# Convolution pipeline placed by an explicit step table over the projection phase, with its frequency product moved to PSUM

A Trainium2 kernel in Tile, reviewed for correctness before it was run.

## The reference

~~~python
import math
import jax, jax.numpy as jnp
from jax import lax
import numpy as np
D_MODEL = 1024
BATCH = 1
SEQ = 2048
DEPTH = 1
GRID_W = 64
CTX_LEN = 256
MIX_DIM = D_MODEL
ATT_DIM = MIX_DIM // 2
CONV_DIM = MIX_DIM - ATT_DIM
HEAD_DIM = 64
N_HEADS = ATT_DIM // HEAD_DIM
NA_ROWS = 8
NA_COLS = 16
CONV_WIDTH = 31
D_FF = 4 * D_MODEL
IN_PROJ_DIM = 3 * ATT_DIM + 2 * CONV_DIM
N_MOD = 6
ROPE_BASE = 10000.0
EPS = 1e-6
kernel_name = 'hymba_na_conformer_dit_block'
def rms_norm(x, g):
    xf = x.astype(jnp.float32)
    y = xf * lax.rsqrt(jnp.mean(xf * xf, axis=-1, keepdims=True) + EPS)
    return (y * g.astype(jnp.float32)).astype(x.dtype)
def modulate(h, shift, scale):
    return h * (1 + scale) + shift
def split_heads(t):
    b, l, _ = t.shape
    return t.reshape(b, l, N_HEADS, HEAD_DIM)
def split_proj(p):
    q = split_heads(p[..., :ATT_DIM])
    k = split_heads(p[..., ATT_DIM:2 * ATT_DIM])
    v = split_heads(p[..., 2 * ATT_DIM:3 * ATT_DIM])
    u = p[..., 3 * ATT_DIM:]
    return q, k, v, u
def rope_half(xh, pos):
    n_pairs = xh.shape[-1] // 2
    inv_freq = ROPE_BASE ** (-jnp.arange(n_pairs, dtype=jnp.float32) / n_pairs)
    ang = pos.astype(jnp.float32)[:, None] * inv_freq[None, :]
    cos = jnp.cos(ang)[None, :, None, :]
    sin = jnp.sin(ang)[None, :, None, :]
    x1 = xh[..., :n_pairs].astype(jnp.float32)
    x2 = xh[..., n_pairs:].astype(jnp.float32)
    return jnp.concatenate([x1 * cos - x2 * sin, x2 * cos + x1 * sin], axis=-1).astype(xh.dtype)
def axial_rope(x, row_pos, col_pos):
    half = HEAD_DIM // 2
    return jnp.concatenate([rope_half(x[..., :half], row_pos),
                            rope_half(x[..., half:], col_pos)], axis=-1)
def conformer_conv(u, kernel, bias, ln_g, ln_b):
    a, b = jnp.split(u, 2, axis=-1)
    h = a * jax.nn.sigmoid(b)
    pad = CONV_WIDTH // 2
    h = lax.conv_general_dilated(h, kernel[:, None, :].astype(h.dtype), window_strides=(1,),
                                 padding=[(pad, pad)], dimension_numbers=('NWC', 'WIO', 'NWC'),
                                 feature_group_count=CONV_DIM) + bias
    hf = h.astype(jnp.float32)
    mu = jnp.mean(hf, axis=-1, keepdims=True)
    var = jnp.mean(jnp.square(hf - mu), axis=-1, keepdims=True)
    hn = (hf - mu) * lax.rsqrt(var + EPS) * ln_g + ln_b
    return jax.nn.silu(hn).astype(u.dtype)
def sq_relu_mlp(h, w1, w2):
    return jnp.square(jax.nn.relu(h @ w1)) @ w2
def context_attention(q, k, v):
    b, lc = q.shape[0], q.shape[1]
    s = jnp.einsum('bqhd,bkhd->bhqk', q, k).astype(jnp.float32) * HEAD_DIM ** -0.5
    p = jax.nn.softmax(s, axis=-1).astype(v.dtype)
    o = jnp.einsum('bhqk,bkhd->bqhd', p, v)
    return o.reshape(b, lc, ATT_DIM)
def neighbourhood_attention(q_rot, q, k_rot, v, k_ctx, v_ctx, rpb):
    b, l, h, dh = q.shape
    rows = l // GRID_W
    kr = min(NA_ROWS, rows)
    scale = dh ** -0.5
    q_rot_g = q_rot.reshape(b, rows, GRID_W, h, dh).transpose(1, 0, 2, 3, 4)
    q_g = q.reshape(b, rows, GRID_W, h, dh).transpose(1, 0, 2, 3, 4)
    k_g = k_rot.reshape(b, rows, GRID_W, h, dh)
    v_g = v.reshape(b, rows, GRID_W, h, dh)
    row_start = np.clip(np.arange(rows) - kr // 2, 0, rows - kr).astype(np.int32)
    col_start = np.clip(np.arange(GRID_W) - NA_COLS // 2, 0, GRID_W - NA_COLS)
    col_idx = (col_start[:, None] + np.arange(NA_COLS)[None, :]).astype(np.int32)
    col_off = (col_idx - np.arange(GRID_W)[:, None] + (NA_COLS - 1)).astype(np.int32)
    rpb_cols = rpb[:, :, col_off]
    def one_row(args):
        qr_rot, qr, r, rs = args
        k_rows = lax.dynamic_slice_in_dim(k_g, rs, kr, axis=1)
        v_rows = lax.dynamic_slice_in_dim(v_g, rs, kr, axis=1)
        kw = k_rows[:, :, col_idx]
        vw = v_rows[:, :, col_idx]
        row_off = rs + jnp.arange(kr) - r + (NA_ROWS - 1)
        bias = rpb_cols[:, row_off].transpose(0, 2, 1, 3)
        s_win = jnp.einsum('bqhd,biqjhd->bhqij', qr_rot, kw).astype(jnp.float32) * scale
        s_win = (s_win + bias.astype(jnp.float32)[None]).reshape(b, h, GRID_W, kr * NA_COLS)
        s_ctx = jnp.einsum('bqhd,bchd->bhqc', qr, k_ctx).astype(jnp.float32) * scale
        p = jax.nn.softmax(jnp.concatenate([s_win, s_ctx], axis=-1), axis=-1).astype(v.dtype)
        p_win = p[..., :kr * NA_COLS].reshape(b, h, GRID_W, kr, NA_COLS)
        p_ctx = p[..., kr * NA_COLS:]
        return (jnp.einsum('bhqij,biqjhd->bqhd', p_win, vw)
                + jnp.einsum('bhqc,bchd->bqhd', p_ctx, v_ctx))
    out = lax.map(one_row, (q_rot_g, q_g, jnp.arange(rows, dtype=jnp.int32), jnp.asarray(row_start)))
    return out.transpose(1, 0, 2, 3, 4).reshape(b, l, h * dh)
def setup_inputs(seed: int = 0) -> dict:
    key = jax.random.key(seed)
    ks = jax.random.split(key, 18)
    n = jax.random.normal
    return {
        'x': n(ks[0], (BATCH, SEQ, D_MODEL), jnp.float32),
        'c': n(ks[1], (BATCH, D_MODEL), jnp.float32),
        'ctx': n(ks[2], (BATCH, CTX_LEN, D_MODEL), jnp.float32),
        'c_ctx': n(ks[3], (D_MODEL,), jnp.float32),
        'w_ada': n(ks[4], (DEPTH, D_MODEL, N_MOD * D_MODEL), jnp.float32) * (0.5 * D_MODEL ** -0.5),
        'b_ada': 0.02 * n(ks[5], (DEPTH, N_MOD * D_MODEL), jnp.float32),
        'norm1_g': 1.0 + 0.02 * n(ks[6], (DEPTH, D_MODEL), jnp.float32),
        'norm2_g': 1.0 + 0.02 * n(ks[7], (DEPTH, D_MODEL), jnp.float32),
        'w_in': n(ks[8], (DEPTH, D_MODEL, IN_PROJ_DIM), jnp.float32) * D_MODEL ** -0.5,
        'dw_kernel': n(ks[9], (DEPTH, CONV_WIDTH, CONV_DIM), jnp.float32) * CONV_WIDTH ** -0.5,
        'dw_bias': 0.02 * n(ks[10], (DEPTH, CONV_DIM), jnp.float32),
        'conv_ln_g': 1.0 + 0.02 * n(ks[11], (DEPTH, CONV_DIM), jnp.float32),
        'conv_ln_b': 0.02 * n(ks[12], (DEPTH, CONV_DIM), jnp.float32),
        'rpb': 0.5 * n(ks[13], (DEPTH, N_HEADS, 2 * NA_ROWS - 1, 2 * NA_COLS - 1), jnp.float32),
        'w_out': n(ks[14], (DEPTH, MIX_DIM, D_MODEL), jnp.float32) * MIX_DIM ** -0.5,
        'w_mlp1': n(ks[15], (DEPTH, D_MODEL, D_FF), jnp.float32) * D_MODEL ** -0.5,
        'w_mlp2': n(ks[16], (DEPTH, D_FF, D_MODEL), jnp.float32) * D_FF ** -0.5,
        'final_g': 1.0 + 0.02 * n(ks[17], (D_MODEL,), jnp.float32),
    }
def reference(x, c, ctx, c_ctx, w_ada, b_ada, norm1_g, norm2_g, w_in, dw_kernel, dw_bias,
              conv_ln_g, conv_ln_b, rpb, w_out, w_mlp1, w_mlp2, final_g):
    l = x.shape[1]
    t = jnp.arange(l, dtype=jnp.int32)
    row_pos = t // GRID_W
    col_pos = t % GRID_W
    silu_c = jax.nn.silu(c)
    silu_cc = jax.nn.silu(c_ctx)[None]
    for i in range(DEPTH):
        last = i == DEPTH - 1
        mod_x = (silu_c @ w_ada[i] + b_ada[i])[:, None, :]
        mod_c = (silu_cc @ w_ada[i] + b_ada[i])[:, None, :]
        sh1, sc1, g1, sh2, sc2, g2 = jnp.split(mod_x, N_MOD, axis=-1)
        csh1, csc1, cg1, csh2, csc2, cg2 = jnp.split(mod_c, N_MOD, axis=-1)
        hx = modulate(rms_norm(x, norm1_g[i]), sh1, sc1)
        hc = modulate(rms_norm(ctx, norm1_g[i]), csh1, csc1)
        qx, kx, vx, ux = split_proj(hx @ w_in[i])
        if last:
            kvc = hc @ w_in[i][:, ATT_DIM:3 * ATT_DIM]
            kc, vc = split_heads(kvc[..., :ATT_DIM]), split_heads(kvc[..., ATT_DIM:])
        else:
            qc, kc, vc, uc = split_proj(hc @ w_in[i])
        qx_rot = axial_rope(qx, row_pos, col_pos)
        kx_rot = axial_rope(kx, row_pos, col_pos)
        attn_x = neighbourhood_attention(qx_rot, qx, kx_rot, vx, kc, vc, rpb[i])
        conv_x = conformer_conv(ux, dw_kernel[i], dw_bias[i], conv_ln_g[i], conv_ln_b[i])
        x_new = x + g1 * (jnp.concatenate([attn_x, conv_x], axis=-1) @ w_out[i])
        hx2 = modulate(rms_norm(x_new, norm2_g[i]), sh2, sc2)
        x_new = x_new + g2 * sq_relu_mlp(hx2, w_mlp1[i], w_mlp2[i])
        if not last:
            attn_c = context_attention(qc, kc, vc)
            conv_c = conformer_conv(uc, dw_kernel[i], dw_bias[i], conv_ln_g[i], conv_ln_b[i])
            ctx = ctx + cg1 * (jnp.concatenate([attn_c, conv_c], axis=-1) @ w_out[i])
            hc2 = modulate(rms_norm(ctx, norm2_g[i]), csh2, csc2)
            ctx = ctx + cg2 * sq_relu_mlp(hc2, w_mlp1[i], w_mlp2[i])
        x = x_new
    return rms_norm(x, final_g)
_drawn_inputs = setup_inputs
def setup_inputs(seed=0):
    import zlib
    import numpy as np
    out = dict(_drawn_inputs(seed))
    spreads = {}
    factors = {'ctx': 3.104,
     'norm1_g': 8.0,
     'norm2_g': 15.718,
     'dw_bias': 24.769,
     'conv_ln_g': 36.202,
     'conv_ln_b': 39.105,
     'rpb': 7.564,
     'final_g': 22.438}
    for name, (base, spread) in spreads.items():
        noise = np.random.default_rng([zlib.crc32(name.encode()), seed]).standard_normal(out[name].shape)
        drawn = base * np.exp(spread * noise) if base else spread * noise
        out[name] = __import__('jax').numpy.asarray(drawn.astype(out[name].dtype))
    for name, factor in factors.items():
        out[name] = (out[name] * factor).astype(out[name].dtype)
    return out
~~~

## The kernel before

This version passed the check below.

Parts that the change does not touch are left out, as marked.

~~~python
from collections import deque
from contextlib import ExitStack
import numpy as np
import concourse.bass as bass
import concourse.tile as tile
from concourse import mybir
from concourse.masks import make_identity
from concourse._compat import with_exitstack
F32 = mybir.dt.float32
F32R = mybir.dt.float32r
BF16 = mybir.dt.bfloat16
AF = mybir.ActivationFunctionType
ALU = mybir.AluOpType
PSUM = bass.MemoryType.PSUM
DRAM = bass.MemoryType.DRAM
P = 128
D = 1024
S = 2048
CTX = 256
ROWS, W = 32, 64
HD = 64
FF = 4096
CW = 31
PAD = CW // 2
NKR, NKC = 8, 16
NEG = -1e30
EPS = 1e-6
KD = D // P
TB = 4
BLK = 1024
NB = S // BLK
CL = P - CW + 1
NCB = -(-S // CL)
HR = CL * (NCB - 1) + P
@with_exitstack
def hybrid_layer(ctx: ExitStack, tc: tile.TileContext, a: dict, out: bass.AP):
    nc = tc.nc
    TE, VE, SE, GE, SY = nc.tensor, nc.vector, nc.scalar, nc.gpsimd, nc.sync
    const = ctx.enter_context(tc.tile_pool(name="const", bufs=1))
    ring = ctx.enter_context(tc.tile_pool(name="ring", bufs=1))
    ps = ctx.enter_context(tc.tile_pool(name="ps", bufs=1, space=PSUM))
    dr = ctx.enter_context(tc.tile_pool(name="dr", bufs=1, space=DRAM))
    pall = ps.tile([P, 4096], F32, name="pall")
    free_ps = deque(range(4))
    def psA(name, hold=None):
        i = free_ps.popleft()
        (free_ps if hold is None else hold).append(i)
        return pall[:, i * 1024:(i + 1) * 1024]
    def raw(name, dt=F32):
        return ring.tile([P, 1024], dt, tag="R", bufs=4, name=name)
    def wtile(name):
        return ring.tile([P, 1024], F32R, tag="W", bufs=8, name=name)
    n_t = [0]
    def ttile(name, pool=None):
# ... lines 55 to 57 left out
        return pool.tile([P, 4096], F32R, tag="T", bufs=2, name=name)
    def gtile(shape, dt, name):
        return ring.tile(shape, dt, tag="G", bufs=4, name=name)
# ... lines 61 to 75 left out
    q_d = dr.tile([4, 2, 2, P, S], F32, name="q_d")
    k_d = dr.tile([4, P, S + CTX], F32, name="k_d")
    VW = ROWS * 40
    v_d = dr.tile([2 * VW + CTX, 2 * 512], F32, name="v_d")
    at_d = dr.tile([4, 2, P, S], F32, name="at_d")
    cv_d = dr.tile([4, P, S], F32, name="cv_d")
    h_d = dr.tile([HR, 512], F32, name="h_d")
    xn_d = dr.tile([S, D], F32, name="xn_d")
    xm_d = dr.tile([S - TB * P, D], F32, name="xm_d")
    xc_d = dr.tile([CTX, D], F32, name="xc_d")
    g_d = dr.tile([3, D], F32, name="g_d")
    rp_d = dr.tile([120, 96], F32, name="rp_d")
    ZL = 120 * 96 + 96
    z_d = dr.tile([32 * ZL + 16384], F32, name="z_d")
    tf_d = dr.tile([8, 2, 32, 15 * 40], F32, name="tf_d")
    ti_d = dr.tile([8, 2, 32, 14 * 40], F32, name="ti_d")
    bias_d = [dr.tile([16, 4, 32, n], F32, name=f"bias_d{i}") for i, n in enumerate((320, 440, 320))]
    ident = const.tile([P, P], F32, name="ident")
    ones = const.tile([P, P], F32, name="ones")
    epst = const.tile([P, 1], F32, name="epst")
    vcol = const.tile([P, 8], F32, name="vcol")
    sil = const.tile([P, 16], F32, name="sil")
    rst = const.tile([P, 16], F32, name="rst")
    tbp = ExitStack()
    tb_ = tbp.enter_context(tc.tile_pool(name="tb", bufs=1))
    ip = ExitStack()
    pa = ip.enter_context(tc.tile_pool(name="pa", bufs=1))
# ... lines 103 to 115 left out
    def x_tile(name):
        return pa.tile([P, D], F32, tag="x", bufs=4, name=name)
# ... lines 118 to 134 left out
    gb = pa.tile([P, D], F32, tag="H", bufs=3, name="gb")
# ... lines 136 to 152 left out
    silr = pa.tile([P, KD, P], F32, tag="cos", name="silr")
# ... lines 154 to 160 left out
    def ada_bias(hf):
        for n in range(2):
            sl = slice(n * 512, (n + 1) * 512)
            TE.matmul(pm[hf][:, sl], onesr, brh[hf][:, sl], start=True, stop=False)
            TE.matmul(pm[hf][:, sl], onesr, brl[hf][:, sl], start=False, stop=False)
    def ada_step(hf, k):
# ... lines 167 to 170 left out
    def norm_mod(tiles, A, B, name, sq=None):
        n = len(tiles)
        ss = pa.tile([P, 4], F32, tag="ss", bufs=2, name=name + "ss")
        for i, xt in enumerate(tiles):
            jk = gtile([P, D], BF16, f"{name}j{i}")
            SE.activation(jk, xt, AF.Square, accum_out=ss[:, i:i + 1])
# ... lines 177 to 182 left out
    def trans(xt, dh, dl, name):
        pt = psA(name)
        for k in range(KD):
            TE.transpose(pt[:, k * P:(k + 1) * P], xt[:, k * P:(k + 1) * P], ident)
        ptv = pt.rearrange("p (k n) -> p k n", k=KD)
        SE.copy(dh, ptv)
        VE.tensor_tensor(dl, ptv, f(dh), ALU.subtract)
# ... lines 190 to 192 left out
    Ar = pa.tile([P, D], F32, name="Ar")
    Br = pa.tile([P, D], F32, name="Br")
    Ac = pa.tile([P, D], F32, tag="acc", bufs=2, name="Ac")
    Bc = pa.tile([P, D], F32, tag="acc", bufs=2, name="Bc")
    T0 = new_T("t00")
    ss0 = pa.tile([P, 4], F32, tag="ss", bufs=2, name="ss0")
# ... lines 199 to 211 left out
    square(1)
    meanwhile = {0: lambda: rstd_of(ss0[:, 0:2], ss0[:, 0:2]), 1: lambda: row_A(Ar, 0, 0), 2: lambda: row_A(Ar, 0, 64),
                 3: lambda: scale0(0), 4: lambda: scale0(1), 5: lambda: row_A(Ac, 64, 0)}
    for k in range(KD):
        ada_step(0, k)
# ... lines 217 to 221 left out
    def bias_start():
# ... lines 223 to 226 left out
        bt_["cm"] = pa.tile([64, 40], F32, name="cm")
# ... lines 228 to 253 left out
    class Mix:
        def __init__(self, u, big, sq):
            self.u, self.big, self.sq = u, big, sq
        def load(self):
            self.load_c()
            self.load_a()
# ... lines 260 to 263 left out
        def load_a(self):
# ... lines 265 to 267 left out
            for j, t in ((0, self.ar), (1, self.sq)):
                for h in range(2):
                    SY.dma_start(t[h * 64:h * 64 + 64].rearrange("p (k n) -> p k n", k=4),
                                 at_d[:, h, j * 64:j * 64 + 64, sl].rearrange("k p n -> p k n"))
            (GE if u else VE).tensor_tensor(self.ar, self.ar, self.sq, ALU.add)
        def split(self):
            u = self.u
            ah, ch = (gtile([P, 1024], F32R, f"m{i}h{u}") for i in "ac")
            al, cl = (raw(f"m{i}l{u}", F32R) for i in "ac")
            SE.copy(ah, self.ar)
            (GE if u else VE).tensor_tensor(al, self.ar, f(ah), ALU.subtract)
            VE.tensor_copy(ch, self.cx)
            VE.tensor_tensor(cl, self.cx, f(ch), ALU.subtract)
            self.hl = [(ah, al), (ch, cl)]
        def get(self, k, t):
            h, l = self.hl[k // 4]
            o = (k % 4) * 256 + t * P
            return h[:, o:o + P], l[:, o:o + P]
    w_in = a["w_in"][0]
    class Win:
        def __init__(self, gi):
            _, self.kind, _, self.segs = groups[gi]
            self.n, self.name = sum(n for _, n in self.segs), f"w{gi}"
            self.kc = 1024 // self.n
            self.chunks = KD // self.kc
            self.r, self.hl, self.loaded = {}, {}, 0
        def load(self, last=None):
            while self.loaded < (last or self.chunks):
                c = self.loaded
                r = raw(f"{self.name}_{c}r")
# ... lines 298 to 303 left out
                self.loaded += 1
        def split(self, last=None):
            while len(self.hl) < (last or self.chunks):
                c = len(self.hl)
                self.load(c + 1)
                r = self.r.pop(c)
                h, l = wtile(f"{self.name}_{c}h"), wtile(f"{self.name}_{c}l")
# ... lines 311 to 317 left out
    BGP = -1000
    def pump(nv, npool):
        for i, (q, n) in enumerate(((bg, nv), (bgp, npool))):
            credit[i] = credit.get(i, 0) + n
            while q and credit[i] > 0:
                cost, fn = q.popleft()
                credit[i] -= cost
                with tc.high_priority(offset=BGP):
                    fn()
            if not q:
                credit[i] = min(credit[i], 0)
    cvc = {}
    def conv_loads():
        br = pa.tile([P, 512], F32, name="cbias")
# ... lines 332 to 334 left out
        raw_ = gtile([P, 2, 512], F32, "dftr")
        SY.dma_start(raw_[:, 0, 0:P + 2 * CL], a["dft"])
        SY.dma_start(raw_[0:CW, 1, 0:2 * P], a["dft_k"])
        z = gtile([P, 512], F32, "hz")
        VE.memset(z, 0.0)
        SY.dma_start(h_d[0:PAD], z[0:PAD])
        SY.dma_start(h_d[PAD + S:HR], z[0:HR - PAD - S])
        cvc.update(br=br, dwr=dwr, raw=raw_)
    def conv_tables():
        ab = pa.tile([P, 2, 512], F32, name="cab")
        dwr, raw_ = cvc.pop("dwr"), cvc.pop("raw")
        pt = psA("pab")
        for z in range(2):
            TE.matmul(pt[:, z * 512:(z + 1) * 512], raw_[0:CW, 1, z * P:(z + 1) * P], dwr, start=True, stop=True)
        VE.tensor_copy(ab, pt.rearrange("p (z n) -> p z n", z=2))
        hl = pa.tile([P, 2, P + 2 * CL], F32R, name="chl")
        r = raw_[:, 0, 0:P + 2 * CL]
        SE.copy(hl[:, 0, :], r)
        VE.tensor_tensor(hl[:, 1, :], r, f(hl)[:, 0, :], ALU.subtract)
        held = []
        cvc.update(ab=ab, hl=hl, held=held, ps=psA("pcv", held))
    class Conv:
        def __init__(self, i):
            self.i, self.t0 = i, i * CL
            self.n = min(CL, S - self.t0)
        def load(self):
            self.w = pa.tile([P, 2, 512], F32R, tag="H", bufs=3, name=f"cw{self.i}")
            SY.dma_start(f(self.w)[:, 0, :], h_d[self.t0:self.t0 + P])
        def split(self):
            SE.copy(self.w[:, 1, :], f(self.w)[:, 0, :])
            VE.tensor_tensor(self.w[:, 0, :], f(self.w)[:, 0, :], f(self.w)[:, 1, :], ALU.subtract)
        def fwd(self):
            i, hl, o = self.i, cvc["hl"], cvc["ps"][:, 0:512]
            mm3(o, hl[:, 0, 0:P], hl[:, 1, 0:P], self.w[:, 1, :], self.w[:, 0, :], True, True)
            y = pa.tile([P, 2, 512], F32, tag="acc", bufs=2, name=f"cy{i}")
            VE.tensor_tensor(y, o.unsqueeze(1).broadcast_to([P, 2, 512]), cvc["ab"], ALU.mult)
            self.yh = pa.tile([P, 2, 512], F32R, tag="H", bufs=3, name=f"cyh{i}")
            self.yl = pa.tile([P, 2, 512], F32R, tag="H", bufs=3, name=f"cyl{i}")
            SE.copy(self.yh, y)
            VE.tensor_tensor(self.yl, y, f(self.yh), ALU.subtract)
        def inv(self):
            i, hl, o = self.i, cvc["hl"], cvc["ps"][0:CL, 512:1024]
            for z in range(2):
                sl = slice(P + z * CL, P + (z + 1) * CL)
                mm3(o, hl[:, 0, sl], hl[:, 1, sl], self.yh[:, z, :], self.yl[:, z, :], z == 0, z == 1)
            self.o = pa.tile([CL, 512], F32, tag="acc", bufs=2, name=f"co{i}")
            st = pa.tile([CL, 10], F32, tag="cst", bufs=2, name=f"cst{i}")
            VE.tensor_tensor(self.o, o, cvc["br"][0:CL], ALU.add)
            VE.bn_stats(st[:, 0:6], self.o)
            VE.bn_aggr(st[:, 6:8], st[:, 0:6])
            rstd_of(st[:, 8:9], st[:, 7:8], 1)
            VE.tensor_scalar(self.o, self.o, st[:, 6:7], st[:, 8:9], ALU.subtract, ALU.mult)
        def turn(self):
            i, o = self.i, cvc["ps"]
            cx = pa.tile([P, 4, CL], F32, tag="ccx", bufs=1, name=f"ccx{i}")
            for k in range(4):
                TE.transpose(o[:, k * CL:(k + 1) * CL], self.o[:, k * P:(k + 1) * P], ident[:CL, :CL])
            for k in range(4):
                SE.activation(cx[:, k, :], o[:, k * CL:(k + 1) * CL], AF.Silu, bias=lnb[:, k:k + 1],
                              scale=lng[:, k:k + 1])
            SY.dma_start(cv_d[:, :, self.t0:self.t0 + self.n].rearrange("k p n -> p k n"), cx[:, :, 0:self.n])
    cvs = [Conv(i) for i in range(NCB)]
    cv_pos = [0]
    def conv_at(d, last):
        i = cv_pos[0] - d
        if 0 <= i < last and not hasattr(cvs[i], f"did{d}"):
            setattr(cvs[i], f"did{d}", True)
            (Conv.inv, Conv.turn)[d - 1](cvs[i])
    def conv_end(last):
        i = cv_pos[0]
        if i < last:
            cvs[i].split()
            cvs[i].fwd()
            if i + 1 < last:
                cvs[i + 1].load()
        cv_pos[0] += 1
    def ada_chunk(ch):
        box = {}
        def load(i):
            n, k = i // KD, i % KD
            r = pa.tile([P, 512], F32, tag="wr", bufs=2, name=f"wr{ch}_{i}")
            SY.dma_start(r, wada[k * P:(k + 1) * P, ch * D + n * 512:ch * D + (n + 1) * 512])
            box[i] = r
        def step(i):
            if i == 0:
                box["a"] = pa.tile([P, D], F32, tag="ada", bufs=1, name=f"ada{ch}")
                load(0)
                return
            if i < 2 * KD:
                load(i)
            r = box.pop(i - 1)
            n, k = (i - 1) // KD, (i - 1) % KD
            acc = box["a"][:, n * 512:(n + 1) * 512]
            if k == 0:
                VE.tensor_scalar(acc, r, sil[:, 0:1], None, ALU.mult)
            else:
                VE.scalar_tensor_tensor(acc, r, sil[:, k:k + 1], acc, ALU.mult, ALU.add)
            if i == 2 * KD:
                pe_todo.append(finish)
        def finish():
            acc = box["a"]
            pg = psA(f"pg{ch}")
            for n in range(2):
                TE.matmul(pg[0:1, n * 512:(n + 1) * 512], ones[:, 0:1], acc[:, n * 512:(n + 1) * 512],
                          start=True, stop=True)
            br = pa.tile([1, D], F32, tag="m1", bufs=2, name=f"br{ch}")
            SY.dma_start(br, a["b_ada"][:, ch * D:(ch + 1) * D])
# ... lines 442 to 447 left out
            SY.dma_start(g_d[row:row + 1, :], br)
        return [(0.6, lambda i=i: step(i)) for i in range(2 * KD + 1)]
    TH = [T0, None]
    def x_half(b, hf):
        tiles = []
        for i in range(4):
            if b == 0 and i < 2:
                xt = pa.tile([P, D], F32, tag="H", bufs=3, name=f"x{b}{hf}{i}")
            elif b == 0 and i == 2:
                xt = pa.tile([P, D], F32, tag="m1", bufs=2, name=f"x{b}{hf}{i}")
            elif b == 0:
                xt = pa.tile([P, D], F32, tag="ada", bufs=1, name=f"x{b}{hf}{i}")
            else:
                xt = x_tile(f"x{b}{hf}{i}")
            t0 = b * BLK + hf * 512 + i * P
            SY.dma_start(xt, xin[t0:t0 + P, :])
            tiles.append(xt)
# ... lines 465 to 471 left out
    def trans_half(tiles, b, hf, which=range(4)):
        if which[0] == 0:
            TH[hf] = new_T(f"t{b}{hf}")
        for i in which:
            sl = slice(i * P, (i + 1) * P)
            trans(tiles[i], TH[hf][0][:, :, sl], TH[hf][1][:, :, sl], f"tr{b}{hf}{i}")
    groups = []
    for b in range(NB):
        for ct in range(2):
            groups.append((b, "u", ct, [(1536 + ct * 256, 256), (2048 + ct * 256, 256)]))
        for sec in range(2):
            for gq in range(2):
                groups.append((b, "qk"[sec], gq, [(sec * 512 + gq * 256, 256)]))
        groups.append((b, "v", 0, [(1024, 512)]))
    pend = {}
    tabs = {}
# ... lines 488 to 490 left out
    def rope_store(b, sec, gq, hf, pt):
        nm = f"{b}{sec}{gq}{hf}"
        cosT, sinT = tabs[b]
        tok = b * BLK + hf * 512
        ps2 = pt.rearrange("p (j n) -> p j n", j=2)
        sw = gtile([P, 2, 512], F32, "sw" + nm)
        m1 = pa.tile([P, 2, 512], F32, tag="m1", bufs=2, name="m1" + nm)
# ... lines 498 to 508 left out
        for u, src in ((0, ps2), (1, m1)):
# ... lines 510 to 514 left out
            for j in range(2):
                for g in range(2):
                    sv = src[:, j, g * 256:(g + 1) * 256].rearrange("p (r h c) -> p h r c", r=4, h=2)
                    hv, lv = (t[:, j, g * 256:(g + 1) * 256].rearrange("p (h r c) -> p h r c", r=4, h=2) for t in (h, l))
                    SE.copy(hv, sv)
                    (VE if u == 0 else GE).tensor_tensor(lv, sv, f(hv), ALU.subtract)
            for hd in range(2):
                for z, t in ((0, h), (1, l)):
                    SY.dma_start(q_d[gq * 2:gq * 2 + 2, hd, u, z * 64:z * 64 + 64, tok:tok + 512].rearrange(
                        "j p n -> p j n"), f(t)[hd * 64:hd * 64 + 64])
    def wide(pt, gets, wget, nxt=None, mid=None):
        for k in range(KD):
            if k == KD // 2 and mid is not None:
                mid()
            for i, get in enumerate(gets):
                lh, ll = get(k)
                rh, rl = wget(k, slice(0, 512))
                mm3(pt[:, i * 512:(i + 1) * 512], lh, ll, rh, rl, k == 0, k == KD - 1)
            if nxt is not None and k % 2 == 1:
                nxt.split(min(k // 2 + 1, nxt.chunks))
    def v_tiles(gets, row, wget, nm, nxt=None, mid=None):
        pt = psA("pv" + nm)
        wide(pt, gets, wget, nxt, mid)
        for gv in range(2):
            vt = gtile([P, 2, 4, 2, HD], F32R, f"vt{nm}{gv}")
            pr = pt.rearrange("p (i v h d) -> p v i h d", i=2, v=2, h=4)[:, gv]
            SE.copy(vt[:, :, :, 0, :], pr)
            VE.tensor_tensor(vt[:, :, :, 1, :], pr, f(vt)[:, :, :, 0, :], ALU.subtract)
            cols = slice(gv * 512, (gv + 1) * 512)
            vf = f(vt).rearrange("p i h s d -> p i (h s d)")
            if row is None:
                SY.dma_start(v_d[2 * VW:2 * VW + CTX, cols].rearrange("(i p) n -> p i n", p=P), vf)
                continue
# ... lines 548 to 552 left out
            if row >= ROWS - 4:
                v_last.append(store)
            else:
                store()
    square(2)
    square(3)
    rstd_of(ss0[:, 2:4], ss0[:, 2:4])
    wnext = Win(0)
    wnext.load()
    wnext.split(2)
    def in_order(start, engines):
        last = {}
        for i in nc.cur_bb.bb.instructions[start:]:
            if i.engine in last:
                tc.add_manual_dep(i, last[i.engine], mybir.DependencyInfo(
                    mybir.DependencyClass.NoSync, mybir.DependencyReason.DATA), reason="in_order")
            if i.engine in engines:
                last[i.engine] = i.name
    def first_x(i):
        trans(x0[i], T0[0][:, :, i * P:(i + 1) * P], T0[1][:, :, i * P:(i + 1) * P], f"tr0{i}")
    scale0(2)
    scale0(3)
    HV = [slice(0, 512), slice(512, 1024)]
# ... lines 576 to 584 left out
    wnext.split()
    def more_x():
        nonlocal xt1
        for i in range(2, 4):
            VE.tensor_tensor(x0[i], x0[i], Br, ALU.add)
        row_A(Ac, 64, 64)
        free_ps.extendleft(pm_held)
        first_x(2)
        first_x(3)
        xt1 = norm_half(x_half(0, 1), 0, 1)
    mix0 = Mix(0, lambda nm: gtile([P, 1024], F32, nm), None)
    NG = len(groups)
    CB0 = (BLK - P + PAD) // CL + 1
    CBS = (CB0, NCB)
    BR = [(0, 18), (1, 0), (1, 1), (1, 4)]
    adas = {ch: ada_chunk(ch) for ch in (2, 3, 4)}
    G0 = NG // NB
    ADA = {(0, 19): 2, (1, 2): 3, (1, 5): 4}
    RATE = {"u": (5.2, 6), "q": (5.2, 4), "k": (5.2, 4), "v": (5.2, 6)}
    xt1 = xd = None
    wgets = {0: wnext}
    v_last = []
    def before(gi):
        nonlocal xd
        b, kind, idx, _ = groups[gi]
        wget = wgets[gi]
        if kind == "u" and idx == 0:
            cosT = pa.tile([P, BLK], F32, tag="cos", name=f"cos{b}")
            sinT = pa.tile([P, BLK], F32, tag="sin", name=f"sin{b}")
            SY.dma_start(cosT, a["cos_t"][:, b * BLK:(b + 1) * BLK])
            SY.dma_start(sinT, a["sin_t"][:, b * BLK:(b + 1) * BLK])
            tabs[b] = (cosT, sinT)
        if b == NB - 1 and kind == "q":
            xd = pa.tile([P, D], F32, tag="ada", bufs=1, name=f"xd{idx}")
            SY.dma_start(xd, xc_d[idx * P:(idx + 1) * P, :])
        if b == NB - 1 and kind == "v":
            v_tiles([lambda k, t=t: ctxT(k, slice(t * P, (t + 1) * P)) for t in range(2)], None,
                    wget, "c")
    def step_(gi, pos, st, nxt):
        b, kind, idx, _ = groups[gi]
        wget = wgets[gi]
        hf = pos // 2 if kind in "uv" else pos
        thv, tlv = TH[hf] if TH[hf] else (None, None)
        gets = []
        for t in range(2):
            sl = slice(pos % 2 * 256 + t * P, pos % 2 * 256 + (t + 1) * P)
            gets.append(lambda k, sl=sl: (thv[:, k, sl], tlv[:, k, sl]))
        if kind == "u":
            ct = idx
            pt = psA(f"pu{b}{ct}{pos}")
            wide(pt, gets, wget, nxt, more_x if b == 0 and st == 0 else None)
            sg = gtile([P, 2, 256], F32, f"sg{b}{ct}{pos}")
            p4 = pt.rearrange("p (t j c) -> p t j c", t=2, j=2)
            SE.activation(sg, p4[:, :, 1, :], AF.Sigmoid)
            VE.tensor_tensor(sg, p4[:, :, 0, :], sg, ALU.mult)
            t0 = PAD + b * BLK + pos * 256
            SY.dma_start(h_d[t0:t0 + 256, ct * 256:(ct + 1) * 256].rearrange("(t p) c -> p t c", p=P), sg)
            if st == 7:
                cv_pos[0] = (0, CB0)[b]
                cvs[cv_pos[0]].load()
                conv_end(CBS[b])
        elif kind in "qk":
            pt = psA(f"p{kind}{b}{idx}{hf}")
            for j in range(2):
                conv_at(2 - j, CBS[b])
                for k in range(KD):
                    lh, ll = wget(k, slice(j * P, (j + 1) * P))
                    mm3(pt[:, j * 512:(j + 1) * 512], lh, ll, thv[:, k, :], tlv[:, k, :], k == 0, k == KD - 1)
            rope_store(b, kind, idx, hf, pt)
            conv_end(CBS[b])
        else:
            conv_at(2, CBS[b])
            if pos >= 2 and b + 1 < NB:
                trans_half(pend["x"], b + 1, 0, (2 * pos - 4, 2 * pos - 3))
            v_tiles(gets, (b * BLK + pos * 256) // W, wget, f"{b}{pos}", nxt, lambda: conv_at(1, CBS[b]))
            conv_end(CBS[b])
        if b == 0 and st == 1:
            trans_half(xt1, 0, 1)
            in_order(n_start, (VE.engine, SE.engine, GE.engine))
        if st == 19 and b + 1 < NB:
            TH[1] = None
            pend["x"] = x_half(b + 1, 1)
        if b > 0 and st == 0:
            norm_half(pend["x"], b, 1)
        if b + 1 < NB and kind == "q" and idx == 1 and hf == 0:
            norm_half(pend["x"], b + 1, 0)
        if b > 0 and st == 1:
            trans_half(pend.pop("x"), b, 1)
        if b == 0 and st == 2:
            ts_ = []
            for i in range(2):
                xt = x_tile(f"xc{i}")
                SY.dma_start(xt, cin[i * P:(i + 1) * P, :])
                ts_.append(xt)
            scale, shift = norm_mod(ts_, Ac, Bc, "nc")
            for i in range(2):
                scale(i)
                shift(i)
                SY.dma_start(xc_d[i * P:(i + 1) * P, :], ts_[i])
        if b == 0 and st == 6:
            bias_start()
            bias_end()
        if b == 0 and 8 <= st < 16:
            bias_head(st - 8)
        if b == 0 and st == 3:
            conv_loads()
        if b == 0 and st == 5:
            conv_tables()
        if (b, st) in BR:
            bias_rows(BR.index((b, st)))
        todo, pe_todo[:] = list(pe_later), list(pe_todo)
        pe_later[:], pe_todo[:] = list(pe_todo), []
        for fn in todo:
            fn()
        if st < 18 or b + 1 == NB:
            pump(*RATE[kind])
        if (b, st) in ADA:
            bg.extend(adas[ADA[b, st]])
    def after(gi):
        nonlocal cth
        b, kind, idx, _ = groups[gi]
        wget = wgets[gi]
        if kind == "q" and idx == 0 and b + 1 < NB:
            pend["x"] = x_half(b + 1, 0)
        if b == NB - 1 and kind == "u" and idx == 1:
            cth = [pa.tile([P, 4, 256], F32R, tag="x", bufs=4, name=f"ct{i}") for i in range(4)]
        if b == NB - 1 and kind == "q":
            i = idx
            xt = xd
            pt = psA(f"ctp{i}")
            for k in range(KD):
                TE.transpose(pt[:, k * P:(k + 1) * P], xt[:, k * P:(k + 1) * P], ident)
            for kq in range(2):
                pv_ = pt[:, kq * 512:(kq + 1) * 512].rearrange("p (k n) -> p k n", k=4)
                dh, dl = cth[kq][:, :, i * P:(i + 1) * P], cth[2 + kq][:, :, i * P:(i + 1) * P]
                SE.copy(dh, pv_)
                VE.tensor_tensor(dl, pv_, f(dh), ALU.subtract)
        if b == NB - 1 and kind == "k":
            pt = psA(f"pck{idx}")
            for j in range(2):
                for k in range(KD):
                    lh, ll = wget(k, slice(j * P, (j + 1) * P))
                    ch_, cl_ = ctxT(k, slice(0, 256))
                    mm3(pt[:, j * 512:j * 512 + 256], lh, ll, ch_, cl_, k == 0, k == KD - 1)
            kk_ = gtile([P, 2, 256], F32, f"kc{idx}")
            SE.activation(kk_, pt.rearrange("p (j n) -> p j n", j=2)[:, :, 0:256], AF.Copy, scale=HD ** -0.5)
            for j in range(2):
                SY.dma_start(k_d[idx * 2 + j][:, S:S + CTX], kk_[:, j, :])
    KT, RAW = {}, {}
    THIRD = ((0, 342), (342, 684), (684, 1024))
# ... lines 735 to 739 left out
    def k_h(pr, hd, hf, lo=0, hi=1024):
        if (pr, hd) not in KT:
            KT[pr, hd] = ttile(f"kt{pr}{hd}")
        VE.tensor_copy(KT[pr, hd][:, hf * 1024 + lo:hf * 1024 + hi], RAW["k", pr, hd, hf][:, lo:hi])
    def k_l(pr, hd, hf, lo=0, hi=1024, eng=GE):
        kt, o = KT[pr, hd], hf * 1024
        eng.tensor_tensor(kt[:, 2048 + o + lo:2048 + o + hi], RAW["k", pr, hd, hf][:, lo:hi],
                          f(kt)[:, o + lo:o + hi], ALU.subtract)
        if hi == 1024:
            RAW.pop(("k", pr, hd, hf))
    steps = []
    for gi in range(NG):
        steps += [(gi, pos) for pos in range(4 if groups[gi][1] in "uv" else 2)]
    NS0 = len(steps) // NB
    for i, (gi, pos) in enumerate(steps):
        kind = groups[gi][1]
        last = i + 1 < len(steps) and steps[i + 1][0] != gi
        nxt = None
        if gi + 1 < NG:
            if gi + 1 not in wgets:
                wgets[gi + 1] = Win(gi + 1)
            w = wgets[gi + 1]
            if kind in "uv":
                if pos == 2:
                    w.load()
                nxt = w if last else None
            elif pos == 0:
                w.split(2)
            else:
                w.load()
        if pos == 0:
            before(gi)
        step_(gi, pos, i % NS0, nxt)
        if last or i + 1 == len(steps):
            after(gi)
            if nxt is None and gi + 1 < NG:
                wgets[gi + 1].split()
            del wgets[gi]
        if i >= len(steps) - 3:
            for hd in range(2):
                if i < len(steps) - 1:
                    load_k(0, hd, i - len(steps) + 3)
                if i >= len(steps) - 2:
                    k_h(0, hd, i - len(steps) + 2)
                    k_l(0, hd, i - len(steps) + 2)
    while bg or bgp or pe_todo or pe_later:
        pump(1, 1)
# ... lines 787 to 803 left out
    SE_ = SC0 + CTX
    at = ExitStack()
    ap = at.enter_context(tc.tile_pool(name="ap", bufs=1, reuse_waits="tile"))
    KC, VC, QT, VT, BT = {}, {}, {}, {}, {}
# ... lines 808 to 813 left out
    def typ(g):
        return 0 if g == 0 else (2 if g == 7 else 1)
    def load_kc(pr):
        vc = ap.tile([P, 2, 2, P], F32R, tag="vc", bufs=2, name=f"vc{pr}")
        SY.dma_start(f(vc), v_d[2 * VW:2 * VW + CTX, pr * 256:(pr + 1) * 256].rearrange("(c p) (h s) -> p c h s", p=P, h=2))
        VC[pr] = vc
        for hd in range(2):
            r = ap.tile([P, 256], F32, tag="kcr", bufs=2, name=f"kcr{pr}{hd}")
# ... lines 822 to 824 left out
    def kc_h(pr, hd):
        KC[pr, hd] = ap.tile([P, 2, 256], F32R, tag="kc", bufs=4, name=f"kc{pr}{hd}")
# ... lines 827 to 844 left out
    def side(p, fk, fc, fw):
        pr, w = p // 16, p % 16
        if 2 <= w < 14:
            j, third = (w - 2) // 3, THIRD[(w - 2) % 3]
            if pr < 3:
                fk(pr + 1, j % 2, j // 2, *third)
            else:
                fw(4 + j, *third)
        elif w >= 14 and pr < 3:
            fc(pr + 1, w - 14)
    def load_q(pr, hf, g):
        q = ap.tile([P, 2, 2, P], F32R, tag="q", bufs=4, name=f"q{pr}{hf}{g}")
# ... lines 857 to 866 left out
    def load_v(pr, hf, g):
        for key, r, n in chunks(hf, g)[0]:
            key = (pr, *key)
            if key in VT:
                continue
            own = len(key) == 4
            n = 40 * min(3, ROWS - r)
            VT[key] = v = ap.tile([P, 2, P], F32R, tag="vo" if own else "v", bufs=8 if own else 12,
# ... lines 875 to 877 left out
    bias_t = deque(ring.tile([P, 1024], F32, tag="W", bufs=8, name=f"bias{i}") for i in range(8))
# ... lines 879 to 892 left out
    score_t = deque(ap.tile([P, SE_], F32, name=f"sb{i}") for i in range(7))
# ... lines 894 to 897 left out
    TW = psA("tw", held)
    TX = psA("tx", held)
    groups_ = [(pr, hf, g) for pr in range(4) for g in range(8) for hf in range(2)]
    NP = len(groups_)
    def qk(p, hd):
# ... lines 903 to 905 left out
        q, kt, kc = QT[pr, hf, g], KT[pr, hd], KC[pr, hd]
        s = psA(f"s{p}_{hd}")
        for z in range(2):
            win = kt[:, z * 2048:(z + 1) * 2048].rearrange("p (r c) -> p r c", c=W)[
# ... lines 910 to 914 left out
    def addmax(p, hd):
# ... lines 916 to 921 left out
        mn = ap.tile([P, 1], F32, tag="mn", bufs=4, name=f"mn{p}_{hd}")
# ... lines 923 to 925 left out
    def expo(p, hd):
        d = st_[p, hd]
        c0, pb = d["c0"], d["pb"]
        d["sm"] = ap.tile([P, 1], F32, tag="sm", bufs=4, name=f"sm{p}_{hd}")
        SE.activation(pb[:, c0:SE_], pb[:, c0:SE_], AF.Exp, bias=d["mn"], scale=-1.0, accum_out=d["sm"])
    def recip(p, hd):
        d = st_[p, hd]
        d["ri"] = ap.tile([P, 1], F32, tag="ri", bufs=4, name=f"ri{p}_{hd}")
# ... lines 934 to 938 left out
    def tr_win(p, hd):
        d = st_[p, hd]
        c0, pb = d["c0"] - 40 * d["ch"][1], d["pb"]
        t = TW[:, hd * 512:(hd + 1) * 512]
        for ch in range(len(d["ch"][0])):
            TE.transpose(t[0:120, ch * P:(ch + 1) * P], pb[:, c0 + 120 * ch:c0 + 120 * ch + 120], ident)
    def win_h(p, hd):
        d = st_[p, hd]
        nch = len(d["ch"][0])
        d["pw"] = gtile([P, 4, 2, P], F32R, f"pw{p}_{hd}")
        d["tv"] = TW[0:120, hd * 512:hd * 512 + nch * P].rearrange("p (c n) -> p c n", c=nch)
        SE.copy(d["pw"][0:120, 0:nch, 0, :], d["tv"])
    def win_l(p, hd):
        d = st_[p, hd]
        pw, nch = d["pw"], len(d["ch"][0])
        VE.tensor_tensor(pw[0:120, 0:nch, 1, :], d["tv"], f(pw)[0:120, 0:nch, 0, :], ALU.subtract)
    TC = TX[:, 0:512].rearrange("p (c n) -> p c n", c=4)
# ... lines 956 to 960 left out
    def ctx_h(p):
        st_[p, "pc"] = pc = ap.tile([P, 4, 2, P], F32R, tag="pc", bufs=2, name=f"pc{p}")
# ... lines 963 to 966 left out
    def pvm(p, hd):
# ... lines 968 to 970 left out
        o = TX[:, 512 + hd * 256:768 + hd * 256]
        for ch, (key, _, n) in enumerate(d["ch"][0]):
            TE.matmul(o, VT[(pr, *key)][0:n, hd, :], pw[0:n, ch, :, :], start=(ch == 0), stop=False)
        for ch in range(2):
            TE.matmul(o, vc[:, ch, hd, :], pc[:, 2 * hd + ch, :, :], start=False, stop=(ch == 1))
    def out_b(p):
        st_.pop((p, "pc"))
        st_[p, "ob"] = ob = ap.tile([P, 2, 256], F32, tag="ob", bufs=1, name=f"ob{p}")
        SE.copy(ob, TX[:, 512:1024].rearrange("p (j n) -> p j n", j=2))
    def fold(p):
        pr, hf, g = groups_[p]
        ob = st_.pop((p, "ob")).rearrange("p h (s r c) -> p h s r c", s=2, r=4)
        if hf == 0:
            st_["ao"] = ap.tile([P, 2, 4, W], F32, tag="ao", bufs=2, name=f"ao{p}")
# ... lines 985 to 990 left out
    OPS = {"C": ctx_h, "c": ctx_l, "X": tr_ctx, "B": out_b, "F": fold,
# ... lines 992 to 996 left out
    CYCLE = (
# ... lines 998 to 1002 left out
    NEED = {"X": [("N0", 0), ("N1", 0), ("c", 1)], "C": [("X", 0), ("V0", 2), ("V1", 2)], "c": [("C", 0)],
# ... lines 1004 to 1093 left out
    xq = ctx.enter_context(tc.tile_pool(name="xq", bufs=1, reuse_waits="tile"))
    XN = TB * 64
    def new_X(b):
        return {n + z: xq.tile([P, kt, XN], F32R, tag=n + z, bufs=1, name=f"x{n}{z}{b}")
                for z in "hl" for n, kt in (("a", 8), ("b", 4), ("t", 16))}
    XOP = {"11": ("a", 0), "21": ("a", 4), "22": ("b", 0), "t1": ("t", 0), "t2": ("t", 4), "t3": ("t", 8),
# ... lines 1100 to 1121 left out
    mp = ctx.enter_context(tc.tile_pool(name="mp", bufs=1, reuse_waits="tile"))
    def tmp(name):
        return mp.tile([P, D], F32, tag="tmp", bufs=2, name=name)
    def row(name):
        return mp.tile([P, D], F32, tag="row", bufs=3, name=name)
    def acc(name):
        return mp.tile([P, D], F32, tag="ac", bufs=TB, name=name)
    def stile(shape, name):
        return mp.tile(shape, F32, tag="s", bufs=3, name=name)
    def xs_tile(name):
        return mp.tile([P, 2, 4, 64], F32, tag="xs", bufs=2, name=name)
    def ctile(name):
        return mp.tile([P, 2, 2, XN], F32, tag="c", bufs=1, name=name)
# ... lines 1135 to 1138 left out
    HK = (1, 0, 7)
# ... lines 1140 to 1146 left out
    X = new_X(0)
# ... lines 1148 to 1203 left out
    NC = FF // 256
    NBL = S // (TB * P)
    CX = [NC - 1] * (NBL - 1) + [NC - 3]
# ... lines 1207 to 1293 left out
    def second(b, c, hid, w2s):
        for tt in range(TB):
# ... lines 1296 to 1319 left out
            if c == NC - 1:
                ss = mp.tile([P, 1], F32, tag="ssf", bufs=2, name=f"ssf{t}")
# ... lines 1322 to 1325 left out
    def last_tile(t, po_, ac):
        ss = mp.tile([P, 2], F32, tag="ssl", bufs=1, name="ssl")
# ... lines 1328 to 1338 left out
    for i, (b, c) in enumerate(steps):
# ... lines 1340 to 1352 left out
        if c == NC - 1 and b + 1 < NBL:
            X = new_X(b + 1)
# ... lines 1355 to 1363 left out
_INS = ['x', 'c', 'ctx', 'c_ctx', 'w_ada', 'b_ada', 'norm1_g', 'norm2_g', 'w_in', 'dw_kernel', 'dw_bias',
# ... lines 1365 to 1394 left out
def kernel(**inputs):
# ... lines 1396 to 1403 left out
    for name, arr in named.items():
        arrays[f"in_{name}"] = arr
        args[name] = nc.dram_tensor(f"in_{name}", arr.shape, _mybir.dt.from_np(arr.dtype), kind="ExternalInput").ap()
    out = nc.dram_tensor("out_0", (1, S, D), F32, kind="ExternalOutput").ap()
# ... lines 1408 to 1412 left out
~~~

## The change

The change spreads the 21 convolution blocks over the 40 projection steps with an explicit table, `ENTER`, in place of the running counter `cv_pos`. Blocks can then also run under the `u` projections, and the convolution's setup moves one step earlier to allow this. The forward stage of a block runs at its entry step, the inverse one step later and the transpose and store two steps later, with the input load one step ahead. The product with the kernel's spectrum goes to a rotating PSUM buffer instead of an SBUF `acc` tile, so that `acc` serves only the inverse stage.

~~~diff
--- before.py
+++ after.py
@@ -365,9 +365,9 @@
             VE.tensor_tensor(self.w[:, 0, :], f(self.w)[:, 0, :], f(self.w)[:, 1, :], ALU.subtract)
         def fwd(self):
             i, hl, o = self.i, cvc["hl"], cvc["ps"][:, 0:512]
             mm3(o, hl[:, 0, 0:P], hl[:, 1, 0:P], self.w[:, 1, :], self.w[:, 0, :], True, True)
-            y = pa.tile([P, 2, 512], F32, tag="acc", bufs=2, name=f"cy{i}")
+            y = psA(f"cy{i}").rearrange("p (z n) -> p z n", z=2)
             VE.tensor_tensor(y, o.unsqueeze(1).broadcast_to([P, 2, 512]), cvc["ab"], ALU.mult)
             self.yh = pa.tile([P, 2, 512], F32R, tag="H", bufs=3, name=f"cyh{i}")
             self.yl = pa.tile([P, 2, 512], F32R, tag="H", bufs=3, name=f"cyl{i}")
             SE.copy(self.yh, y)
@@ -393,22 +393,21 @@
                 SE.activation(cx[:, k, :], o[:, k * CL:(k + 1) * CL], AF.Silu, bias=lnb[:, k:k + 1],
                               scale=lng[:, k:k + 1])
             SY.dma_start(cv_d[:, :, self.t0:self.t0 + self.n].rearrange("k p n -> p k n"), cx[:, :, 0:self.n])
     cvs = [Conv(i) for i in range(NCB)]
-    cv_pos = [0]
-    def conv_at(d, last):
-        i = cv_pos[0] - d
-        if 0 <= i < last and not hasattr(cvs[i], f"did{d}"):
-            setattr(cvs[i], f"did{d}", True)
+    now = [0]
+    def conv_at(d):
+        i = ENTER.get(now[0] - d)
+        if i is not None:
             (Conv.inv, Conv.turn)[d - 1](cvs[i])
-    def conv_end(last):
-        i = cv_pos[0]
-        if i < last:
+    def conv_end():
+        i = ENTER.get(now[0])
+        if i is not None:
             cvs[i].split()
             cvs[i].fwd()
-            if i + 1 < last:
-                cvs[i + 1].load()
-        cv_pos[0] += 1
+        i = ENTER.get(now[0] + 1)
+        if i is not None:
+            cvs[i].load()
     def ada_chunk(ch):
         box = {}
         def load(i):
             n, k = i // KD, i % KD
@@ -593,10 +592,10 @@
         first_x(3)
         xt1 = norm_half(x_half(0, 1), 0, 1)
     mix0 = Mix(0, lambda nm: gtile([P, 1024], F32, nm), None)
     NG = len(groups)
-    CB0 = (BLK - P + PAD) // CL + 1
-    CBS = (CB0, NCB)
+    ENTER = {n: i for i, n in enumerate([5, 6, 7, *range(12, 19), *range(24, 28), *range(32, 39)])}
+    assert len(ENTER) == NCB
     BR = [(0, 18), (1, 0), (1, 1), (1, 4)]
     adas = {ch: ada_chunk(ch) for ch in (2, 3, 4)}
     G0 = NG // NB
     ADA = {(0, 19): 2, (1, 2): 3, (1, 5): 4}
@@ -631,34 +630,32 @@
             gets.append(lambda k, sl=sl: (thv[:, k, sl], tlv[:, k, sl]))
         if kind == "u":
             ct = idx
             pt = psA(f"pu{b}{ct}{pos}")
-            wide(pt, gets, wget, nxt, more_x if b == 0 and st == 0 else None)
+            conv_at(2)
+            wide(pt, gets, wget, nxt, more_x if b == 0 and st == 0 else lambda: conv_at(1))
             sg = gtile([P, 2, 256], F32, f"sg{b}{ct}{pos}")
             p4 = pt.rearrange("p (t j c) -> p t j c", t=2, j=2)
             SE.activation(sg, p4[:, :, 1, :], AF.Sigmoid)
             VE.tensor_tensor(sg, p4[:, :, 0, :], sg, ALU.mult)
             t0 = PAD + b * BLK + pos * 256
             SY.dma_start(h_d[t0:t0 + 256, ct * 256:(ct + 1) * 256].rearrange("(t p) c -> p t c", p=P), sg)
-            if st == 7:
-                cv_pos[0] = (0, CB0)[b]
-                cvs[cv_pos[0]].load()
-                conv_end(CBS[b])
+            conv_end()
         elif kind in "qk":
             pt = psA(f"p{kind}{b}{idx}{hf}")
             for j in range(2):
-                conv_at(2 - j, CBS[b])
+                conv_at(2 - j)
                 for k in range(KD):
                     lh, ll = wget(k, slice(j * P, (j + 1) * P))
                     mm3(pt[:, j * 512:(j + 1) * 512], lh, ll, thv[:, k, :], tlv[:, k, :], k == 0, k == KD - 1)
             rope_store(b, kind, idx, hf, pt)
-            conv_end(CBS[b])
+            conv_end()
         else:
-            conv_at(2, CBS[b])
+            conv_at(2)
             if pos >= 2 and b + 1 < NB:
                 trans_half(pend["x"], b + 1, 0, (2 * pos - 4, 2 * pos - 3))
-            v_tiles(gets, (b * BLK + pos * 256) // W, wget, f"{b}{pos}", nxt, lambda: conv_at(1, CBS[b]))
-            conv_end(CBS[b])
+            v_tiles(gets, (b * BLK + pos * 256) // W, wget, f"{b}{pos}", nxt, lambda: conv_at(1))
+            conv_end()
         if b == 0 and st == 1:
             trans_half(xt1, 0, 1)
             in_order(n_start, (VE.engine, SE.engine, GE.engine))
         if st == 19 and b + 1 < NB:
@@ -685,11 +682,11 @@
             bias_start()
             bias_end()
         if b == 0 and 8 <= st < 16:
             bias_head(st - 8)
-        if b == 0 and st == 3:
+        if b == 0 and st == 2:
             conv_loads()
-        if b == 0 and st == 5:
+        if b == 0 and st == 4:
             conv_tables()
         if (b, st) in BR:
             bias_rows(BR.index((b, st)))
         todo, pe_todo[:] = list(pe_later), list(pe_todo)
@@ -751,9 +748,9 @@
     for gi in range(NG):
         steps += [(gi, pos) for pos in range(4 if groups[gi][1] in "uv" else 2)]
     NS0 = len(steps) // NB
     for i, (gi, pos) in enumerate(steps):
-        kind = groups[gi][1]
+        now[0], kind = i, groups[gi][1]
         last = i + 1 < len(steps) and steps[i + 1][0] != gi
         nxt = None
         if gi + 1 < NG:
             if gi + 1 not in wgets:
~~~

## The check

The check is the build for the chip, then a run in the instruction-level simulator with its race detector on. The run must end, and the outputs must be finite and agree with the reference within bounds. The ways it can end:

A. it passes
B. a data race: two accesses to the same memory (SBUF, PSUM or DRAM) that nothing orders, a PSUM bank conflict among them
C. a semaphore race: a wait that different increments can meet, or an increment or clear that is not ordered with a wait and can change what the wait sees
D. deadlock or hang: instructions wait on each other for ever, whether the build finds the cycle, the simulator stops, or the run times out
E. NaN or inf turns up in an output or on the way
F. wrong values: finite, but they differ from the reference by more than the check allows
G. a read of memory that was never written or still holds another tile's data, or an access out of bounds
H. the build refuses the kernel: no space, an operand or instruction that the hardware rules do not allow, or a check of the builder such as low-precision accumulation
I. the chip stops the program with an error

## The review, before the run

**Geometry.** `CL` = 128 - 31 + 1 = 98, `NCB` = 21 and `HR` = 2088. Each block of tokens has 4+4+2+2+2+2+4 = 20 steps, so `now[0]` runs from 0 to 39. In block 0, `u` ct=0 is steps 0-3 and ct=1 is steps 4-7. In block 1 they are steps 20-23 and 24-27. `ENTER` holds 3+7+4+7 = 21 entries, so the assert holds. The assert counts entries and says nothing about data readiness.

**h_d, written by the `u` steps and read by `Conv.load`.** Conv i reads rows 98i to 98i+127 and all 512 columns. A `u` step writes 256 rows from `PAD + b * BLK + pos * 256`, but only 256 columns. A load is issued by `conv_end` one step before entry.
- Conv 0 loads at step 4 and needs rows 0-127. The padding comes from `conv_loads` at step 2, and columns 256-511 come from step 4's DMA, issued just before `conv_end()`. Safe.
- Conv 1 (rows 98-225, step 5) and conv 2 (rows 196-323, step 6) are covered. Convs 3-9 end at row 1009, below 1039. Safe.
- Conv 10 enters at 24, so it loads at step 23. It needs rows 980-1107, and rows from 1039 belong to block 1. Columns 0-255 of those rows were written at step 20. Columns 256-511 are written by ct=1, pos 0, which is step 24. The load is therefore traced before its producer. Tile orders the later write after the read (WAR), so the read takes 69 rows by 256 columns that nothing visible has written.
- Convs 11, 12 and 13 load at steps 24, 25 and 26 and need rows up to 1205, 1303 and 1401. Covered.

The old code loaded conv 10 at step 27, after all of block 1's `u` steps.

The simulator holds NaN in those DRAM bytes. The DMA brings them into `self.w`, `split` copies and subtracts them, and the DFT matmul spreads them over every frequency of those channels. `bn_stats` over 512 channels then spoils whole tokens, and `cv_d` carries them to the output.

**cv_d tail.** Conv 20 enters at 38. Its `inv` runs at 39 and its `turn` would need `now[0]` = 40, which does not exist. No changed line drains the pipeline after the loop. Previously conv 20 entered at 37 and turned at 39. `cv_d[:, :, 1960:2048]` is thus left unwritten, and the mixing phase reads it later. This is a second, independent source of NaN.

**Block 0 to block 1 hand-over.** Conv 9 enters at 18, inverts at 19 and turns at 20 through the new `conv_at(2)` in the `u` branch. Safe.

**PSUM.** `conv_tables` holds one of the four 1024-column regions and leaves three to rotate. `cy` is produced and consumed inside `fwd`. The step's own `pt` has its readers traced before it, and Tile orders reuse of the region. The product has one PSUM input (`o`) and one SBUF input (`ab`), writes fp32, and fills two banks. This meets the Trainium skill's "PSUM — Partial Sum Buffer" limit of one PSUM tensor input for VectorE and its 4-byte write rule. The inverse issued in the middle of `wide` writes the held region, so it does not touch the open accumulation in `pt`. Safe.

**Slots.**
- `H` has 3: `w`, `yh` and `yl`. The next `w` reuses the old one after the forward matmuls, and the next `yh`/`yl` follow the inverse. The two `H` tiles of the first `x_half` are last read at step 1.
- `acc` has 2: `Ac`/`Bc` are last used at step 2, and `co` alternates with each `turn` traced before the next `inv`.
- `G`: `dftr` lives from step 2 to step 4, the same span as before, shifted by one step.

No slot cycle found.

**Order within setup.** `conv_tables` at step 4 precedes the first `fwd` at step 5. The conditional lambda keeps `more_x` at step 0.

**Numerics.** The high/low split is unchanged, and fp32 in PSUM loses nothing.

**Least trusted place.** The entry 24 in `ENTER` together with `ENTER.get(now[0] + 1)`, then entry 38. Both bring never-written DRAM into arithmetic. A DMA of such bytes is not an access to an earlier tile's data, so the likely symptom is NaN, although the tool may name it as an unwritten read.

Chances: A 3%, B 1%, C 1%, D 3%, E 55%, F 3%, G 32%, H 2%, I 0%.

Forecast: E

## The result

The version produced NaN or inf.

~~~text
NonfiniteError: h_d_72 has 17664 nan elements, 26.953125%
~~~

## The repair

A later version passed the same check. Against the failing version:

~~~diff
--- before.py
+++ after.py
@@ -587,19 +587,19 @@
         for i in range(2, 4):
             VE.tensor_tensor(x0[i], x0[i], Br, ALU.add)
         row_A(Ac, 64, 64)
         free_ps.extendleft(pm_held)
         first_x(2)
         first_x(3)
         xt1 = norm_half(x_half(0, 1), 0, 1)
     mix0 = Mix(0, lambda nm: gtile([P, 1024], F32, nm), None)
     NG = len(groups)
-    ENTER = {n: i for i, n in enumerate([5, 6, 7, *range(12, 19), *range(24, 28), *range(32, 39)])}
+    ENTER = {n: i for i, n in enumerate([5, 6, 7, *range(12, 19), *range(25, 28), 29, *range(31, 38)])}
     assert len(ENTER) == NCB
     BR = [(0, 18), (1, 0), (1, 1), (1, 4)]
     adas = {ch: ada_chunk(ch) for ch in (2, 3, 4)}
     G0 = NG // NB
     ADA = {(0, 19): 2, (1, 2): 3, (1, 5): 4}
     RATE = {"u": (5.2, 6), "q": (5.2, 4), "k": (5.2, 4), "v": (5.2, 6)}
     xt1 = xd = None
     wgets = {0: wnext}
     v_last = []
~~~

## Why

**The fault.** The entry 24 in `ENTER = {n: i for i, n in enumerate([5, 6, 7, *range(12, 19), *range(24, 28), *range(32, 39)])}` acts together with the early load in `conv_end`, `i = ENTER.get(now[0] + 1)` followed by `cvs[i].load()`. Ten entries come before 24, so it belongs to conv 10, whose load is traced at the end of step 23.

Conv 10 starts at `self.t0` = 10 * 98 = 980 and reads `h_d[self.t0:self.t0 + P]`, which is rows 980 to 1107 across all 512 columns. Block 1's rows begin at `PAD + b * BLK` = 15 + 1024 = 1039. Steps 20 to 23 are the `u` steps with `ct` = 0, and each writes columns 0 to 255 of its rows. Columns 256 to 511 of rows 1039 to 1294 are stored only by `ct` = 1, `pos` = 0, which is step 24. The load comes before that store in code order, so Tile sees a read followed by a write and has no reason to make the read wait for that store.

**The message.** Rows 1039 to 1107 are 69 rows, and 69 * 256 = 17664. The slice read has 128 * 512 = 65536 elements, and 17664 / 65536 = 26.953125%. Both figures match the tool's text exactly. The size of that view points to this load's source, so the NaN was reported on `h_d` itself and not after the transform.

The old code set the block 1 position at `st == 7`, global step 27. Conv 10 was loaded there, after every `u` store of block 1.

**The repair.** Replacing `*range(24, 28)` by `*range(25, 28), 29` puts conv 10 at 25, so its load falls at step 24. In the `u` branch `conv_end()` follows the `SY.dma_start` into `h_d`, so the missing columns are stored before the load in code order, and Tile orders the load after the store. The later loads hold too:
- Conv 11 loads at step 25 and needs rows up to 1205, stored by step 24.
- Conv 12 loads at step 26 and needs rows up to 1303, stored by step 25.
- Conv 13 has to leave 27, which now belongs to conv 12. It enters at 29 and loads at 28, after the last `u` step.

This is a cure: the bytes are produced before they are read.

**The second half of the line.** `*range(32, 39)` became `*range(31, 38)`, which has nothing to do with the message. It moves conv 20 from 38 to 37, so `inv` falls at 38 and `turn` at 39, the last step. With 38, `turn` would have needed step 40, and the loop has only 40 steps, 0 to 39. By the code shown, the columns of `cv_d` for tokens 1960 to 2047 would then never be stored. The failing run reported the earlier fault, so this one was not observed.

The PSUM product `cy`, the earlier `conv_loads` and `conv_tables`, the `conv_at` signature and the assert are unchanged in the version that passed, so none of them by itself is the cause.

**Not settled.** A version with only entry 24 moved was not run, so no run shows how the missing `turn` of conv 20 would be reported. Lines between the step loop and the attention phase are left out. No line shown there calls `turn`.

## On a chip

It would do harm: conv 10's load is ordered before the store that fills those 69 rows by 256 columns, so the chip would convolve whatever DRAM held there and could give wrong, possibly finite, values with no error. This rests on the order in the code and was not run on a chip; if conv 20's `turn` is indeed missing, `cv_d` would likewise keep old bytes for its last 88 tokens.

## The review in hindsight

The review found the fault and chose the letter the run gave. The deciding step was to turn `ENTER` into absolute steps and compare conv 10's load at step 23 with the store of "Columns 256-511", which it placed at step 24. Its "69 rows by 256 columns" is exactly the tool's 17664 elements.

It carried the NaN on through `split`, the transform, `bn_stats` and `cv_d`. That chain was not needed, because the check named `h_d` itself.

Its second finding, conv 20's `turn` falling on step 40, agrees with the repair's change of the last range. The failing run did not reach a report of it. The doubt between E and G was reasonable: the cause is a read of unwritten memory, and the simulator reported it by the NaN found there.

## What to carry to other kernels

When a running counter is replaced by an explicit step table, work out for each entry which step issues its load and which step issues the last store into every row and column of that load. A row filled in column halves by different passes is ready for a full-width read only after the second pass has stored its half. Tile orders conflicting accesses as the code traces them, so a load traced too early is ordered ahead of its producer and gets no wait on it. Check also that the last entry plus the pipeline depth still falls inside the loop: a check on the number of entries shows neither.
